# A change to a kernel

A Trainium2 kernel in Tile. Each change is traced through the code before it is run; then its result is given, and at the end why.

## The inputs

From the reference program:

~~~python
D_MODEL = 1024
BATCH = 1
SEQ = 512
DEPTH = 2
DEC_BATCH = 8
DEC_SEQ = 1
PAST_LEN = 256
PAGE_SIZE = 128
N_A_LAYERS = DEPTH // 2
N_B_LAYERS = DEPTH - N_A_LAYERS
POOL_WINDOWS = (2, 4, 8, 16)
N_POOL_GROUPS = len(POOL_WINDOWS)
POOL_GROUP_DIM = D_MODEL // N_POOL_GROUPS
POOL_BUF = max(POOL_WINDOWS) - 1
N_HEADS = 16
HEAD_DIM = D_MODEL // N_HEADS
N_KV_HEADS = 4
Q_PER_KV = N_HEADS // N_KV_HEADS
N_BRANCH = 3
CMP_BLOCK = 32
CMP_STRIDE = 16
CMP_HIDDEN = 2 * HEAD_DIM
SEL_BLOCK = 64
N_SELECT = 16
WINDOW = 512
D_FF = 4 * D_MODEL
Q_BLOCK = 64
RMS_EPS = 1e-6
FORCED_PRIORITY = 1e6
kernel_name = 'yoco_pool_nsa_decoder_step'
_drawn_inputs = setup_inputs
def setup_inputs(seed: int = 0) -> dict:
    key = jax.random.key(seed)
    ks = jax.random.split(key, 24)
    nrm = jax.random.normal
    f32 = jnp.float32
    n_pages = PAST_LEN // PAGE_SIZE
    n_used = DEC_BATCH * n_pages
    n_phys = n_used + n_used // 4
    win_buf = min(WINDOW, PAST_LEN)
    qg_out = N_HEADS * HEAD_DIM + N_BRANCH * N_HEADS
    kv_out = N_BRANCH * 2 * N_KV_HEADS * HEAD_DIM
    page_table = jax.random.permutation(ks[5], n_phys)[:n_used].astype(jnp.int32).reshape(DEC_BATCH, n_pages)
    return {
        'x_prompt': nrm(ks[0], (BATCH, SEQ, D_MODEL), f32),
        'x_sample': nrm(ks[1], (DEC_BATCH, DEC_SEQ, D_MODEL), f32),
        'state_pool': nrm(ks[2], (DEC_BATCH, N_A_LAYERS, POOL_BUF, D_MODEL), f32),
        'cache_kv_pages': nrm(ks[3], (n_phys, PAGE_SIZE, 2, 2, N_KV_HEADS, HEAD_DIM), f32),
        'state_win': nrm(ks[4], (DEC_BATCH, win_buf, 2, N_KV_HEADS, HEAD_DIM), f32),
        'page_table': page_table,
        'norm_mix': 1.0 + 0.02 * nrm(ks[6], (DEPTH, D_MODEL), f32),
        'norm_mlp': 1.0 + 0.02 * nrm(ks[7], (DEPTH, D_MODEL), f32),
        'w_up': nrm(ks[8], (DEPTH, D_MODEL, D_FF), f32) * D_MODEL ** -0.5,
        'w_down': nrm(ks[9], (DEPTH, D_FF, D_MODEL), f32) * D_FF ** -0.5,
        'pool_w': nrm(ks[10], (N_A_LAYERS, N_POOL_GROUPS, POOL_GROUP_DIM, POOL_GROUP_DIM), f32) * POOL_GROUP_DIM ** -0.5,
        'pool_scale': 1.0 + 0.02 * nrm(ks[11], (N_A_LAYERS, D_MODEL), f32),
        'norm_kv': 1.0 + 0.02 * nrm(ks[12], (D_MODEL,), f32),
        'w_kv': nrm(ks[13], (D_MODEL, kv_out), f32) * D_MODEL ** -0.5,
        'cmp_pe': 0.1 * nrm(ks[14], (2, CMP_BLOCK, HEAD_DIM), f32),
        'cmp_w1': nrm(ks[15], (2, CMP_BLOCK * HEAD_DIM, CMP_HIDDEN), f32) * (CMP_BLOCK * HEAD_DIM) ** -0.5,
        'cmp_w2': nrm(ks[16], (2, CMP_HIDDEN, HEAD_DIM), f32) * CMP_HIDDEN ** -0.5,
        'w_qg': nrm(ks[17], (N_B_LAYERS, D_MODEL, qg_out), f32) * D_MODEL ** -0.5,
        'b_gate': 0.01 * nrm(ks[18], (N_B_LAYERS, N_BRANCH * N_HEADS), f32),
        'w_o': nrm(ks[19], (N_B_LAYERS, N_HEADS * HEAD_DIM, D_MODEL), f32) * (N_HEADS * HEAD_DIM) ** -0.5,
        'norm_final': 1.0 + 0.02 * nrm(ks[20], (D_MODEL,), f32),
    }
def setup_inputs(seed=0):
    import zlib
    import numpy as np
    out = dict(_drawn_inputs(seed))
    spreads = {}
    factors = {'norm_mix': 2.694,
     'pool_scale': 3.758,
     'norm_kv': 23.396,
     'b_gate': 200.0,
     'norm_final': 24.924,
     'norm_mlp': 8.0,
     'cmp_pe': 47.126,
     'cache_kv_pages': 8.0}
    for name, (base, spread) in spreads.items():
        noise = np.random.default_rng([zlib.crc32(name.encode()), seed]).standard_normal(out[name].shape)
        drawn = base * np.exp(spread * noise) if base else spread * noise
        out[name] = jnp.asarray(drawn.astype(out[name].dtype))
    for name, factor in factors.items():
        out[name] = (out[name] * factor).astype(out[name].dtype)
    return out
~~~

## The kernel

This version passes the check below. Parts that the changes do not touch are left out, as marked.

~~~python
from contextlib import ExitStack
import numpy as np
import concourse.bass as bass
import concourse.tile as tile
from concourse import mybir
from concourse._compat import with_exitstack
F32 = mybir.dt.float32
F32R = mybir.dt.float32r
I32 = mybir.dt.int32
AF = mybir.ActivationFunctionType
OP = mybir.AluOpType
AX = mybir.AxisListType
PSUM = bass.MemoryType.PSUM
P = 128
D = 1024
KT = D // P
SEQ = 512
NB = 8
TOK = SEQ + NB
HN = TOK // 2
FF = 4096
NH = 16
HD = 64
NG = 4
NR = 4
EPS = 1e-6
MASK = -1.0e30
FLOOR = -1.0e29
CMASK = -1.0e33
KC = (32, 0)
PW = P + 1
WINDOWS = (2, 4, 8, 16)
SLOPES = [float(np.exp2(np.float32(-0.5 * (h + 1)))) for h in range(NH)]
# ... lines 34 to 59 left out
    for qt in range(4):
# ... lines 61 to 63 left out
    row = np.arange(P)
    rg, rb, rr = row // 32, (row // 4) % 8, row % 4
# ... lines 66 to 68 left out
    same = rb[:, None] == cbb[None, :]
# ... lines 70 to 85 left out
_CONST = ["ident", "band", "sband", "dist", "cmpd", "sampb", "samps", "idx"]
@with_exitstack
def tile_step(ctx, tc, I, O):
    nc = tc.nc
    V, S, G, T = nc.vector, nc.scalar, nc.gpsimd, nc.tensor
    def f(ap):
        return ap.bitcast(F32)
    def pool(name, bufs=1, **kw):
        return tc.tile_pool(name=name, bufs=bufs, reuse_waits="tile", **kw)
# ... lines 95 to 99 left out
    def bank(tag="aux", bufs=4):
        return ps.tile([P, 512], F32, name=tag, tag=tag, bufs=bufs)
    ident = const.tile([P, P], F32, name="ident")
    nc.sync.dma_start(ident, I["ident"])
    ones = const.tile([P, P], F32, name="ones")
    V.memset(ones, 1.0)
    later = []
    def load_w(parts):
        raw = wp.tile([P, KT, 256], F32, name="wraw", tag="wraw", bufs=3)
        for dst, src in parts(raw):
            nc.sync.dma_start(dst, src)
        if later:
            with tc.issue_after(nc.cur_bb.bb.instructions[-1]):
                later.pop(0)()
        return raw
    def split_w(raw_ap, m=P, eng=None):
        hi = wp.tile([P, KT, P], F32R, name="whi", tag="whi", bufs=4)
        lo = wp.tile([P, KT, P], F32R, name="wlo", tag="wlo", bufs=4)
        h_, l_ = hi[:, :, :m], lo[:, :, :m]
        if len(raw_ap.shape) == 4:
            a = raw_ap.shape[2]
            h_ = h_.rearrange("p k (a c) -> p k a c", a=a)
            l_ = l_.rearrange("p k (a c) -> p k a c", a=a)
        S.activation(h_, raw_ap, AF.Copy)
        (eng or V).tensor_tensor(l_, raw_ap, f(h_), OP.subtract)
        return hi, lo
# ... lines 126 to 143 left out
    def new_stream():
        xpool.close()
        t = xpool.enter_context(pool("x", side="right")).tile([P, KT, TOK], F32, name="xT")
        xT[:] = [t[:, k] for k in range(KT)]
        return t
    xTt = new_stream()
    def rsqrt(r, a, tmp):
        S.activation(r, a, AF.Sqrt)
        V.reciprocal(r, r)
        V.tensor_tensor(tmp, r, r, OP.mult)
        V.tensor_tensor(tmp, tmp, a, OP.mult)
        V.tensor_scalar(tmp, tmp, -0.5, 1.5, OP.mult, OP.add)
        V.tensor_tensor(r, r, tmp, OP.mult)
    def add_square(tp, sqacc, k):
        if k == 0:
            S.activation(sqacc[0], xT[0], AF.Square)
        else:
            t = tp.tile([P, TOK], F32, name="sq", tag="sq", bufs=2)
            S.activation(t, xT[k], AF.Square)
            if k < KT - 1:
                G.tensor_tensor(sqacc[0], sqacc[0], t, OP.add)
            else:
                sqacc.append(t)
    def mean_tok(sqacc):
        b = bank()
        a = const.tile([P, 5], F32, name="ma", tag="ma", bufs=2)
# ... lines 170 to 179 left out
    def spread(dst, r, tp):
        dg = tp.tile([P, TOK], F32, name="dg", tag="sq", bufs=2)
        for i in range(5):
            n = P if i < 4 else NB
            V.tensor_scalar(dg[:, i * P : i * P + n], ident[:, :n], r[:, i : i + 1], None, OP.mult)
        b, b2 = bank(), bank()
        T.matmul(b, ones, dg[:, :SEQ], start=True, stop=True)
        T.matmul(b2[:, :NB], ones[:NB], dg[:NB, SEQ:], start=True, stop=True)
        S.activation(dst[:, :SEQ], b, AF.Copy)
        V.tensor_copy(dst[:, SEQ:], b2[:, :NB])
    def new_x():
        return [act.tile([P, KT, TOK], F32R, name=n, tag=n) for n in ("xh", "xl")]
    def split_x(gcol, tiles=None):
        xht, xlt = tiles or new_x()
        out = []
        for k in range(KT):
            xh, xl = xht[:, k], xlt[:, k]
            S.activation(xh, xT[k], AF.Copy, scale=gcol[:, k : k + 1])
            V.scalar_tensor_tensor(xl, xT[k], gcol[:, k : k + 1], f(xh), OP.mult, OP.subtract)
            out.append((xh, xl))
        return out
    gT = const.tile([P, 56], F32, name="gT")
    kcS = const.tile([P, 2, P], F32, name="kcS")
    vcS = const.tile([P, 2 * P], F32, name="vcS")
    idx = const.tile([P, 48], I32, name="idx")
    sumd = dram.tile([P, 2, 512], F32, name="sumd")
    w2 = const.tile([P, 2, HD], F32, name="w2")
    def silu(e, z, acc, bias):
        V.tensor_scalar(z, acc, bias, -80.0, OP.add, OP.max)
        S.activation(e, z, AF.Exp, scale=-1.0)
        G.tensor_scalar(e, e, 1.0, 1.0, OP.add, OP.mult)
        V.reciprocal(e, e)
        G.tensor_tensor(z, z, e, OP.mult)
    w1v = I["cmp_w1"].rearrange("k (b t p) m -> t p k b m", b=2, p=P)
    def load_w1(tp, t):
        w1 = tp.tile([P, 2, 2, P], F32, name="w1", tag="w1", bufs=2)
        for kv in range(2):
            nc.scalar.dma_start(w1[:, kv], w1v[t, :, kv])
        return w1
    def compress_samples(tp):
# ... lines 220 to 223 left out
        def load(t):
            gat = tp.tile([P, 2, 512], F32, name="gat", tag="gat", bufs=2)
            for a2 in range(2):
                c = 2 * t + a2
                G.indirect_dma_start(gat[:, a2], None, cache512, bass.IndirectOffsetOnAxis(ap=idx[:, c : c + 1], axis=0))
            loaded[t] = (load_w1(tp, t), gat)
# ... lines 230 to 232 left out
        for t in range(8):
# ... lines 234 to 236 left out
            perm = tp.tile([P, 8, 2, HD], F32, name="perm", tag="perm", bufs=1)
            V.tensor_copy(perm, gat.rearrange("p a (h d) -> p h a d", h=8))
            oh = tp.tile([P, 2, 513], F32R, name="oh", tag="oh", bufs=1)
            ol = tp.tile([P, 2, 513], F32R, name="ol", tag="ol", bufs=1)
            for o_ in (oh, ol):
                S.activation(o_[:, :, 512:513], ones[:, :2].unsqueeze(2), AF.Copy, scale=0.0)
            wh = tp.tile([P, 2, 2, P], F32R, name="w1h", tag="w1h", bufs=1)
            wl = tp.tile([P, 2, 2, P], F32R, name="w1l", tag="w1l", bufs=1)
            S.activation(wh, w1, AF.Copy)
            V.tensor_tensor(wl, w1, f(wh), OP.subtract)
            yield
            for kv in range(2):
                b = bank()
                for h in range(4):
                    T.transpose(b[:, h * P : (h + 1) * P], perm[:, kv * 4 + h].rearrange("p a d -> p (a d)"), ident)
                S.activation(oh[:, kv, :512], b, AF.Copy)
                V.tensor_tensor(ol[:, kv, :512], b, f(oh[:, kv, :512]), OP.subtract)
                yield
# ... lines 255 to 261 left out
        out = tp.tile([P, 2, 512], F32, name="sums", tag="perm", bufs=1)
        for kv in range(2):
            S.activation(out[:, kv], acc[kv], AF.Copy)
        nc.gpsimd.dma_start(sumd, out)
    def finish_samples(tp, pebias, sums):
        hid = tp.tile([P, 2, 512], F32, name="hid")
        for kv in range(2):
            silu(sums[:, kv], hid[:, kv], sums[:, kv], pebias[:, kv : kv + 1])
            yield
        b = bank()
        for g in range(NG):
            gp, par = g // 2, g % 2
            T.matmul(
                b[par * HD : (par + 1) * HD, gp * P : (gp + 1) * P], w2[:, 0], hid[:, 0, g * P : (g + 1) * P],
                start=True, stop=True,
            )
        V.tensor_copy(kcS.rearrange("p a b -> p (a b)"), b[:, :256])
        yield
        b = bank()
        for g in range(NG):
            T.matmul(b[:, g * HD : (g + 1) * HD], hid[:, 1, g * P : (g + 1) * P], w2[:, 1], start=True, stop=True)
        V.tensor_copy(vcS, b[:, :256])
    def compress_prompt(tp, opP, kst, vcP):
        sums = tp.tile([P, 2, 512], F32, name="sums")
        nc.gpsimd.dma_start(sums, sumd)
        per = tp.tile([32, P], F32, name="per")
        nc.scalar.dma_start(per, I["cmp_pe"].rearrange("k (t a) d -> (k t) (a d)", a=2))
        b = bank()
        T.transpose(b[:, :32], per, ident[:32, :32])
        V.tensor_copy(opP[:, :, :, P:].rearrange("p k t b -> p k b t"), b[:, :32].rearrange("p (k b t) -> p k b t", k=2, b=2))
        acc = bank()
        for t in range(8):
            w1 = load_w1(tp, t)
            for kv in range(2):
                for b2 in range(2):
                    T.matmul(
                        acc[:, kv * PW : (kv + 1) * PW], w1[:, kv, b2], opP[:, kv, t, b2 : b2 + PW],
                        start=(t == 0 and kv == 0 and b2 == 0), stop=(t == 7 and b2 == 1), skip_group_check=True,
                    )
            yield
        pebias = tp.tile([P, 2], F32, name="pebias")
        for kv in range(2):
            V.tensor_copy(pebias[:, kv : kv + 1], acc[:, kv * PW + P : (kv + 1) * PW])
        hid = tp.tile([P, 2, P], F32, name="hidP")
        e = tp.tile([P, P], F32, name="silu_eP")
        for kv in range(2):
            silu(e, hid[:, kv], acc[:, kv * PW : kv * PW + P], pebias[:, kv : kv + 1])
        yield
        b = bank()
        for half in range(2):
            T.matmul(b[half * HD : (half + 1) * HD, :P], w2[:, 0], hid[:, 0], start=True, stop=True, skip_group_check=True)
        for g in range(NG):
            kh, kl = kst[g][0]
            S.activation(kh[:, :32], b[:, g * 32 : (g + 1) * 32], AF.Copy)
            V.tensor_tensor(kl[:, :32], b[:, g * 32 : (g + 1) * 32], f(kh[:, :32]), OP.subtract)
        yield
        b = bank()
        for g in range(NG):
            T.matmul(b[:32, g * HD : (g + 1) * HD], hid[:, 1, g * 32 : g * 32 + 32], w2[:, 1], start=True, stop=True)
        V.tensor_copy(vcP, b[:32, :256].rearrange("p (g d) -> p g d", g=NG))
        yield
        yield from finish_samples(tp, pebias, sums)
    class Steps:
        def __init__(self, gen, skip=0):
            self.gen, self.skip = gen, skip
        def __call__(self, n=1):
            for _ in range(n):
                if self.skip:
                    self.skip -= 1
                    continue
                if self.gen is not None and next(self.gen, self) is self:
                    self.gen = None
        def rest(self):
            while self.gen is not None:
                self.skip = 0
                self()
    with pool("st") as st:
        xt = []
        rows = st.tile([56, P], F32, name="rows")
        sband = st.tile([P, 4, NB], F32, name="sband")
        band = st.tile([P, 2, 4, 144], F32, name="band")
        for i in range(4):
            t = st.tile([P, D], F32, name=f"xt{i}")
            nc.sync.dma_start(t, I["x_prompt"][0, i * P : (i + 1) * P, :])
            xt.append(t)
            if i == 0:
                for r0, v in ((0, "norm_mix"), (16, "norm_mlp"), (32, "norm_kv"), (40, "norm_final"), (48, "pool_scale")):
                    src = I[v] if len(I[v].shape) == 1 else I[v].rearrange("a c -> (a c)")
                    n = src.shape[0] // P
                    nc.sync.dma_start(rows[r0 : r0 + n, :], src.rearrange("(a c) -> a c", c=P))
                nc.sync.dma_start(band[:, 0], I["band"].rearrange("p (a g c) -> a p g c", a=2, g=4)[0])
            if i == 1:
                nc.sync.dma_start(band[:, 1], I["band"].rearrange("p (a g c) -> a p g c", a=2, g=4)[1])
                nc.sync.dma_start(sband, I["sband"].rearrange("p (g c) -> p g c", g=4))
        xs = st.tile([NB, D], F32, name="xs")
        nc.gpsimd.dma_start(xs, I["x_sample"].rearrange("b t d -> (b t) d"))
        gbc = st.tile([P, D], F32, name="gbc")
        nc.gpsimd.dma_start(gbc[:NB], I["norm_mix"][0].unsqueeze(0).broadcast_to([NB, D]))
        us = st.tile([P, D], F32, name="us")
        nc.sync.dma_start(us[8:128, :], I["state_pool"].rearrange("b a j d -> (b a j) d"))
        pw = load_w(lambda r: [(r.rearrange("p (g k) m -> p g k m", g=4), I["pool_w"][0].rearrange("g (k p) m -> p g k m", p=P))])
        nc.gpsimd.dma_start(gbc[96:128], I["norm_mix"][0].unsqueeze(0).broadcast_to([32, D]))
        pg = st.tile([P, 1], I32, name="pg")
# ... lines 365 to 367 left out
        idf = st.tile([P, 48], F32, name="idf")
        nc.gpsimd.dma_start(idf, I["idx"])
        ss = st.tile([P, 5], F32, name="ss")
        V.memset(ss, 1.0)
        rst = st.tile([P, 5], F32, name="rst")
        rtmp = st.tile([P, 5], F32, name="rtmp")
        bands = []
        for n, tiles in ((P, (0, 1)), (P, (2, 3)), (NB, (4,))):
            for i in tiles:
                t = xt[i] if i < 4 else xs
                junk = st.tile([P, D], F32, name="junk", tag="junk", bufs=2)
                S.activation(junk[:n], t, AF.Square, accum_out=ss[:n, i : i + 1])
            c = slice(tiles[0], tiles[-1] + 1)
            V.tensor_scalar(ss[:n, c], ss[:n, c], 1.0 / D, EPS, OP.mult, OP.add)
            rsqrt(rst[:n, c], ss[:n, c], rtmp[:n, c])
            for i in tiles:
                if i < 4:
                    bi = st.tile([P, 4, 144], F32, name=f"band{i}")
                    V.tensor_scalar(bi, band[:, min(i, 1)], rst[:, i : i + 1], None, OP.mult)
                    bands.append(bi)
                else:
                    G.tensor_scalar(us[:NB], xs, rst[:NB, 4:5], 1.0, OP.mult, OP.mult)
                    G.tensor_tensor(us[:NB], us[:NB], gbc[:NB], OP.mult)
        psx = bank()
        for k in range(KT):
            T.transpose(psx[:, k * NB : (k + 1) * NB], xs[:, k * P : (k + 1) * P], ident[:NB, :NB])
        V.tensor_copy(xTt[:, :, SEQ:], psx[:, :64].rearrange("p (k c) -> p k c", k=KT))
        b = bank()
        T.transpose(b[:, :56], rows, ident[:56, :56])
        V.tensor_copy(gT, b[:, :56])
        for i in range(4):
            for hf in range(2):
                b = bank()
                for k in range(4):
                    T.transpose(b[:, k * P : (k + 1) * P], xt[i][:, (hf * 4 + k) * P : (hf * 4 + k + 1) * P], ident)
                dst = xTt[:, hf * 4 : hf * 4 + 4, i * P : (i + 1) * P]
                V.tensor_copy(dst, b.rearrange("p (k c) -> p k c", k=4))
        dh = st.tile([P, KT, TOK], F32R, name="dh")
        dl = st.tile([P, KT, TOK], F32R, name="dl")
# ... lines 407 to 413 left out
        for half in range(2):
# ... lines 415 to 435 left out
        sqacc = [st.tile([P, TOK], F32, name="sqacc")]
# ... lines 437 to 439 left out
        u3 = st.tile([P, D], F32, name="junk", tag="junk", bufs=2)
# ... lines 441 to 443 left out
        nc.gpsimd.dma_start(O["pool_sample"][:, 0, 14, :], us[:NB])
        later.append(lambda: nc.sync.dma_start(O["pool_sample"][:, 0, 0:14, :], I["state_pool"][:, 0, 1:15, :]))
        pgf = st.tile([P, 2], F32, name="pgf")
        V.tensor_scalar(pgf[:, 0:1], pg, 256.0, None, OP.mult)
        V.tensor_scalar(pgf[:, 1:2], pg, 512.0, None, OP.mult)
        V.tensor_scalar(idx[:, 0:16], idf[:, 0:16], pgf[:, 0:1], None, OP.add)
        V.tensor_scalar(idx[:, 16:48], idf[:, 16:48], pgf[:, 1:2], None, OP.add)
    def mlp(layer, xs, mean, filler=None, done=None):
        wu = I["w_up"][layer].rearrange("(k p) (c m) -> c p k m", p=P, m=256)
        wd = I["w_down"][layer].rearrange("(c k p) (j m) -> c j p k m", p=P, k=KT, m=256)
        with pool(f"mlp{layer}") as mp:
            V.reciprocal(mean, mean)
            rstd2 = mp.tile([P, TOK], F32, name="rstd2")
            spread(rstd2, mean, mp)
            yacc = mp.tile([P, KT, TOK], F32, name="yacc")
            sqacc = [mp.tile([P, TOK], F32, name="sqacc")]
            steps = Steps(filler(mp) if filler else None, 8)
            hs, raws = {}, {}
            def up(c, tiles):
                hs.setdefault(c, [])
                for i in tiles:
                    if i % 2 == 0:
                        raws["up"] = load_w(lambda r: [(r, wu[c * 4 + i // 2])])
                    hi, lo = split_w(raws["up"][:, :, (i % 2) * P : (i % 2 + 1) * P])
                    o = dense(hi, lo, xs)
                    r = mp.tile([P, TOK], F32, name="relu", tag="relu", bufs=2)
                    for n in range(2):
                        S.activation(r[:, n * HN : (n + 1) * HN], o[n][:, :HN], AF.Relu)
                    hh = mp.tile([P, TOK], F32R, name="hh", tag="hh", bufs=10)
                    hl = mp.tile([P, TOK], F32R, name="hl", tag="hl", bufs=10)
                    S.activation(hh, r, AF.Square)
                    V.tensor_tensor(r, r, r, OP.mult)
                    V.tensor_tensor(hl, r, f(hh), OP.subtract)
                    hs[c].append((hh, hl))
                    steps()
            def down(c):
                mean2 = None
                for j in range(4):
                    raw = load_w(lambda r: [(r, wd[c, j])])
                    for mm in range(2):
                        m = j * 2 + mm
# ... lines 485 to 487 left out
                        for n in range(2):
                            hn = slice(n * HN, (n + 1) * HN)
                            if c == 0:
                                S.activation(y[:, hn], o[n][:, :HN], AF.Copy)
                            elif c < 3:
                                V.tensor_tensor(y[:, hn], o[n][:, :HN], y[:, hn], OP.add)
                            else:
                                if n == 0:
                                    t = mp.tile([P, TOK], F32, name="relu", tag="relu", bufs=2)
                                V.tensor_tensor(t[:, hn], o[n][:, :HN], rstd2[:, hn], OP.mult)
                                V.tensor_tensor(xT[m][:, hn], y[:, hn], t[:, hn], OP.add)
                        if c == 2:
                            V.tensor_tensor(y, y, rstd2, OP.mult)
                            G.tensor_tensor(y, y, xT[m], OP.add)
                        if c == 3:
                            add_square(mp, sqacc, m)
# ... lines 504 to 514 left out
            S.activation(const.tile([P, 1], F32, name="warm", tag="warm", bufs=2), f(hs[3][7][0][:, 0:1]), AF.Sqrt)
            mean2 = down(3)
            steps.rest()
            return mean2
    for b_ in range(NB):
        later.append(
            lambda b_=b_: nc.sync.dma_start(O["win_sample"][b_, 0:255], I["state_win"][b_, 1:256])
        )
    mean1 = mlp(0, x1, mean0, compress_samples)
    with pool("at") as ap_:
        kst = [
            [[ap_.tile([P, KC[br] + SEQ], F32R, name=f"kst{g}{br}{i}") for i in range(2)] for br in range(2)]
            for g in range(NG)
        ]
        kS = ap_.tile([P, 2, 2, NB], F32, name="kS")
        vT = ap_.tile([P, 2, 2, 4, P], F32, name="vT")
        vnew = ap_.tile([NB, 4, P], F32, name="vnew")
        vcP = ap_.tile([32, NG, HD], F32, name="vcP")
        gate = ap_.tile([P, 4, 48], F32, name="gate")
        gS = ap_.tile([P, 3], F32, name="gS")
        rstdd = dram.tile([P, TOK], F32, name="rstdd")
        with pool("at1") as p1:
            opP = p1.tile([P, 2, 8, P + 2], F32, name="opP")
            with pool("at2") as p2:
                xtiles = new_x()
                xa = split_x(gT[:, 32:40], xtiles)
                r = p2.tile([P, 5], F32, name="r")
                rt = p2.tile([P, 5], F32, name="rt")
                rsqrt(r, mean1, rt)
                rstd = p2.tile([P, TOK], F32, name="rstd")
                spread(rstd, r, p2)
                nc.gpsimd.dma_start(rstdd, rstd)
                steps = Steps(compress_prompt(p2, opP, kst, vcP), 4)
                def scaled(dst, o, r, m=P):
                    for n in range(2):
                        sl = slice(n * HN, (n + 1) * HN)
                        V.tensor_tensor(dst[:m, sl], o[n][:m, :HN], r[:m, sl], OP.mult)
                wk = I["w_kv"].rearrange("(k p) (c m) -> c p k m", p=P, m=256)
                kvp = O["kv_rows_prompt"].rearrange("b (i p) r k g d -> p (b i) (r k g d)", p=P)
                wnp = O["win_prompt"].rearrange("b (i p) k g d -> p (b i) (k g d)", p=P)
                for mt in range(12):
                    br, kv, gp = mt // 4, (mt // 2) % 2, mt % 2
                    if mt % 4 == 0:
                        kvS = p2.tile([NB, 4, P], F32, name="kvS", tag="kvS", bufs=1)
                    if mt % 2 == 0:
                        raw = load_w(lambda r: [(r, wk[mt // 2])])
                    hi, lo = split_w(raw[:, :, gp * P : (gp + 1) * P])
                    o = dense(hi, lo, xa)
                    t = p2.tile([P, TOK], F32, name="kvt", tag="kvt", bufs=2)
                    scaled(t, o, rstd)
                    if br and kv == 0:
                        V.tensor_copy(kS[:, br - 1, gp], t[:, SEQ:])
                        for par in range(2):
                            hs_ = slice(par * HD, (par + 1) * HD)
                            kh, kl = [k[:, KC[br - 1] :] for k in kst[gp * 2 + par][br - 1]]
                            for half, eng in ((par, V), (1 - par, G)):
                                h2 = slice(half * HD, (half + 1) * HD)
                                S.activation(kh[h2], t[hs_, :SEQ], AF.Copy)
                                eng.tensor_tensor(kl[h2], t[hs_, :SEQ], f(kh[hs_]), OP.subtract)
                    b = bank()
                    for i in range(4):
                        T.transpose(b[:, i * P : (i + 1) * P], t[:, i * P : (i + 1) * P], ident)
                    if br and kv:
                        tm = vT[:, br - 1, gp]
                    else:
                        tm = p2.tile([P, 4, P], F32, name="tm", tag="tm", bufs=2)
                    S.activation(tm, b.rearrange("p (i c) -> p i c", i=4), AF.Copy)
                    if br < 2:
                        nc.sync.dma_start(kvp[:, :, mt * P : (mt + 1) * P], tm)
                    else:
                        nc.sync.dma_start(wnp[:, :, (mt - 8) * P : (mt - 7) * P], tm)
                    b = bank()
                    T.transpose(b[:NB, :P], t[:, SEQ:], ident)
                    S.activation(kvS[:, mt % 4], b[:NB, :P], AF.Copy)
                    if br and kv:
                        V.tensor_copy(vnew[:, (br - 1) * 2 + gp], b[:NB, :P])
                    if br == 0:
                        for par in range(2):
                            src = t[par * HD : (par + 1) * HD, :SEQ].rearrange("p (s t a) -> p t a s", t=8, a=2)
                            g = gp * 2 + par
                            for a2 in range(2):
                                dst = opP[a2 * HD : (a2 + 1) * HD, kv, :, g * 32 : (g + 1) * 32]
                                if a2:
                                    V.tensor_copy(dst, src[:, :, a2, :])
                                else:
                                    S.activation(dst, src[:, :, a2, :], AF.Copy)
                    if mt % 4 == 3:
                        if br < 2:
                            dst = O["kv_rows_sample"][:, 0, br].rearrange("b k g d -> b (k g d)")
                        else:
                            dst = O["win_sample"][:, 255].rearrange("b k g d -> b (k g d)")
                        nc.sync.dma_start(dst, kvS.rearrange("p a b -> p (a b)"))
# ... lines 607 to 609 left out
                spill = dram.tile([P, KT, TOK], F32, name="spill")
                nc.sync.dma_start(spill, xTt)
                raw = load_w(lambda r: [(r[:, :, :48], wq[:, 1024:].rearrange("(k p) c -> p k c", p=P))])
                hi, lo = split_w(raw[:, :, :48], 48)
                o = dense(hi, lo, xa, m=48)
                zg = p2.tile([P, TOK], F32, name="zg", tag="kvt", bufs=2)[:48]
                bg = p2.tile([48, 1], F32, name="bg")
                nc.sync.dma_start(bg, I["b_gate"].rearrange("a c -> c a"))
                scaled(zg, o, rstd, 48)
                V.tensor_scalar(zg, zg, bg, -80.0, OP.add, OP.max)
                S.activation(zg, zg, AF.Exp, scale=-1.0)
                b = bank()
                for i in range(4):
# ... lines 623 to 627 left out
                gs8 = p2.tile([NB, 48], F32, name="gs8")
# ... lines 629 to 636 left out
        qst = [[aq_.tile([P, SEQ], F32R, name=f"qst{g}{r}") for r in range(NR)] for g in range(NG)]
        cache256 = I["cache_kv_pages"].rearrange("n t r k h d -> (n t r k) (h d)")
        swin = I["state_win"].rearrange("b (s a) k h d -> (b s) a k (h d)", a=16)
        def rows4(br, kv, c):
            t = aq_.tile([P, 4, 256], F32, name="rw", tag="rw", bufs=3)
            if br == 0:
                for a2 in range(4):
                    pos = 16 + kv * 16 + c * 4 + a2
                    G.indirect_dma_start(
                        t[:, a2], None, cache256, bass.IndirectOffsetOnAxis(ap=idx[:, pos : pos + 1], axis=0)
                    )
            else:
                nc.sync.dma_start(t, swin[:, c * 4 : (c + 1) * 4, kv])
            return t
        ahead = [rows4(0, 0, c) for c in range(3)]
        qall = aq_.tile([P, 2, HD], F32, name="qall")
        V.memset(qall, 0.0)
        def queries(tp, gp, rstd8):
            for rp in range(2):
                def parts(raw):
                    out = []
                    rv = raw.rearrange("p k (a c) -> p k a c", a=2)
                    for par in range(2):
                        c0 = (gp * 2 + par) * 256 + rp * P
                        out.append((rv[:, :, par], wq[:, c0 : c0 + P].rearrange("(k p) c -> p k c", p=P)))
                    return out
                raw = load_w(parts).rearrange("p k (a c) -> p k a c", a=2)
                for rr in range(2):
# ... lines 665 to 667 left out
                    t = tp.tile([P, TOK], F32, name="ppT", tag="ppT", bufs=4)
# ... lines 669 to 679 left out
        def attend_samples(tp):
            samps = sp.tile([P, NB + P], F32, name="samps")
# ... lines 682 to 684 left out
            first = [True]
            def pv(gp, lhsT, rhs, last=False):
                T.matmul(
                    po[:, gp * HD : (gp + 1) * HD], lhsT, rhs[:, gp * HD : (gp + 1) * HD], start=first[0], stop=last,
                    skip_group_check=True,
                )
                first[0] = False
            def qk(out, rhs):
                for gp in range(2):
                    T.matmul(out[gp * HD : (gp + 1) * HD], qall[:, gp], rhs(gp), start=True, stop=True, skip_group_check=True)
            def weigh(tiles, mx, gcol):
                nm = sp.tile([P, 1], F32, name="nm", tag="nm", bufs=2)
                V.tensor_reduce(nm, mx, AX.X, OP.max, negate=True)
                sm = sp.tile([P, 2], F32, name="sm", tag="sm", bufs=2)
# ... lines 699 to 707 left out
            def biased(out, b, bias, mx):
                V.tensor_tensor_reduce(out, b, bias, scale=1.0, scalar=FLOOR, op0=OP.add, op1=OP.max, accum_out=mx)
            b = bank()
            qk(b[:, :P], lambda gp: kcS[:, gp])
            pc = sp.tile([P, P], F32, name="pc")
            mx = sp.tile([P, 5], F32, name="mx", tag="mx", bufs=2)
# ... lines 714 to 716 left out
            for br in range(2):
                s = wp.tile([P, 2048], F32, name="sS", tag="wraw", bufs=3)
                sn = sp.tile([P, NB], F32, name="sN", tag="sN", bufs=2)
                mx = sp.tile([P, 5], F32, name="mx", tag="mx", bufs=2)
                for c in range(4):
                    rk = ahead.pop(0) if ahead else rows4(br, 0, c)
                    kt_ = tp.tile([P, 2, 512], F32, name="ktc", tag="ktc", bufs=1)
                    for gp in range(2):
                        b = bank()
                        for a2 in range(4):
                            T.transpose(b[:, a2 * P : (a2 + 1) * P], rk[:, a2, gp * P : (gp + 1) * P], ident)
                        if gp:
                            V.tensor_copy(kt_[:, gp], b)
                        else:
                            S.activation(kt_[:, gp], b, AF.Copy)
                    b = bank()
                    qk(b, lambda gp: kt_[:, gp])
                    cs = slice(c * 512, (c + 1) * 512)
                    sb = sp.tile([P, 512], F32, name="sb", tag="sb", bufs=1)
                    nc.sync.dma_start(sb, I["sampb"][:, cs])
                    biased(s[:, cs], b, sb, mx[:, c : c + 1])
                    yield
                    if br == 0 and c == 0:
                        b = bank()
                        T.transpose(b[:, :P], pc, ident)
                        pcT = sp.tile([P, P], F32, name="pcT")
                        V.tensor_copy(pcT, b[:, :P])
                        for gp in range(2):
                            pv(gp, vcS[:, gp * P : (gp + 1) * P], pcT)
                b = bank()
                qk(b[:, :NB], lambda gp: kS[:, br, gp])
                biased(sn, b[:, :NB], samps[:, :NB], mx[:, 4:5])
                weigh([s, sn], mx, gS[:, br + 1 : br + 2])
                yield
                for c in range(4):
                    rv = rows4(br, 1, c)
                    b = bank()
                    for a2 in range(4):
                        c0 = (c * 4 + a2) * P
                        T.transpose(b[:, a2 * P : (a2 + 1) * P], s[:, c0 : c0 + P], ident)
                    pT = sp.tile([P, 512], F32, name="pT", tag="pT", bufs=2)
                    S.activation(pT, b, AF.Copy)
                    for a2 in range(4):
                        for gp in range(2):
                            pv(gp, rv[:, a2, gp * P : (gp + 1) * P], pT[:, a2 * P : (a2 + 1) * P])
                    yield
                b = bank()
                T.transpose(b[:NB, :P], sn, ident)
                pn = sp.tile([NB, P], F32, name="pn", tag="pn", bufs=2)
                V.tensor_copy(pn, b[:NB, :P])
                for gp in range(2):
                    pv(gp, vnew[:, br * 2 + gp], pn, last=(br == 1 and gp == 1))
            for gp in range(2):
                for par in range(2):
                    hs_ = slice(par * HD, (par + 1) * HD)
                    src = po[hs_, gp * HD + par * 32 : gp * HD + par * 32 + 32].rearrange("p (b r) -> p r b", r=4)
                    dh = ot[0][hs_, gp * 4 : gp * 4 + 4, SEQ:]
                    dl = ot[1][hs_, gp * 4 : gp * 4 + 4, SEQ:]
                    S.activation(dh, src, AF.Copy)
                    V.tensor_tensor(dl, src, f(dh), OP.subtract)
        sp = late.enter_context(pool("sa"))
        with pool("pa") as pp_:
            dist = pp_.tile([P, SEQ], F32, name="dist")
            nc.sync.dma_start(dist, I["dist"])
            pcs = wp.tile([P, 4, NH, 32], F32, name="pcs", tag="wraw", bufs=3)
            cmpd = pp_.tile([P, 4, 32], F32, name="cmpd")
            nc.sync.dma_start(cmpd, I["cmpd"].rearrange("p (q n) -> p q n", q=4))
            units, outs, cmx = {}, {}, {}
            count, heap = [0], [None]
            half = NH // 2
            def compressed(gp, qt):
                hh_ = slice(gp * half, (gp + 1) * half)
                pc = pcs[:, qt, hh_]
                sm = cmx.pop((gp, qt))
                G.tensor_tensor(pc, pc, sm.unsqueeze(2).broadcast_to([P, half, 32]), OP.subtract)
                S.activation(pc, pc, AF.Exp)
                V.tensor_reduce(sm, pc, AX.X, OP.add)
                V.tensor_scalar(sm, sm, 1e-30, None, OP.max)
                V.reciprocal(sm, sm)
                gv = gate[:, qt].rearrange("p (h c) -> p h c", c=3)
                V.tensor_tensor(sm, sm, gv[:, hh_, 0], OP.mult)
                G.tensor_tensor(pc, pc, sm.unsqueeze(2).broadcast_to([P, half, 32]), OP.mult)
            def scores(g, qt, br):
                ks, qs = kst[g], qst[g]
                gp, w = g // 2, (qt + 1) * P
                cuts = [0, w] if w + KC[br] <= 512 else [0, w // 2, w]
                nh = len(cuts) - 1
                mx = pp_.tile([P, NR, 2], F32, name="pmx", tag="pmx", bufs=8)[:, :, :nh]
                if br == 0 and g % 2 == 0:
                    cmx[gp, qt] = pp_.tile([P, half], F32, name="csm", tag="csm", bufs=3)
                st_ = []
                for r in range(NR):
                    h = g % 2 * NR + r
                    per = (8, 4, 2, 2)[qt]
                    if h % per == 0:
                        tag = ("whi", "wlo")[count[0] % 2]
                        count[0] += 1
                        heap[0] = wp.tile([P, per, 1024 // per], F32, name="s", tag=tag, bufs=4)
                    s = heap[0][:, h % per, :w]
                    slope = SLOPES[g * 4 + r]
                    for c in range(nh):
                        b = bank("mm")
                        k0, k1 = cuts[c] + (KC[br] if c else 0), cuts[c + 1] + KC[br]
                        for i in range(2):
                            T.matmul(
                                b[:, : k1 - k0], qs[r][:, qt * P : (qt + 1) * P], ks[br][i][:, k0:k1],
                                start=(i == 0), stop=(i == 1),
                            )
                        n0 = 0 if c else KC[br]
                        V.tensor_tensor_reduce(
                            s[:, cuts[c] : cuts[c + 1]], b[:, n0 : k1 - k0],
                            dist[:, 384 - qt * P + cuts[c] : 384 - qt * P + cuts[c + 1]], scale=slope, scalar=FLOOR,
                            op0=OP.add, op1=OP.max, accum_out=mx[:, r, c : c + 1],
                        )
                        if n0:
                            V.tensor_tensor_reduce(
                                pcs[:, qt, g * NR + r], b[:, :n0], cmpd[:, qt], scale=slope, scalar=FLOOR,
                                op0=OP.add, op1=OP.max, accum_out=cmx[gp, qt][:, h : h + 1],
                            )
                    st_.append(s)
                units[g, qt, br] = (st_, mx)
            def weights(g, qt, br):
                st_, mx = units[g, qt, br]
                nm = pp_.tile([P, NR], F32, name="pnm", tag="pnm", bufs=6)
                sm = pp_.tile([P, NR], F32, name="psm", tag="psm", bufs=6)
                if mx.shape[2] == 1:
                    V.tensor_scalar(nm, mx[:, :, 0], -1.0, None, OP.mult)
                else:
                    V.tensor_reduce(nm, mx, AX.X, OP.max, negate=True)
                for r in range(NR):
                    S.activation(st_[r], st_[r], AF.Exp, bias=nm[:, r : r + 1], accum_out=sm[:, r : r + 1])
                V.tensor_scalar(sm, sm, 1e-30, None, OP.max)
                V.reciprocal(sm, sm)
                for r in range(NR):
                    c = (g * 4 + r) * 3 + br + 1
                    (V if r == 3 else G).tensor_scalar(
                        st_[r], st_[r], sm[:, r : r + 1], gate[:, qt, c : c + 1], OP.mult, OP.mult
                    )
            def values(gp, qt, br):
                sts = [units.pop((gp * 2 + par, qt, br))[0] for par in range(2)]
                if br == 0:
                    outs["o"] = bank()
                o = outs["o"]
                def product(lhsT, pTs, start, stop):
                    for par in range(2):
                        T.matmul(
                            o[par * HD : (par + 1) * HD], lhsT(par), pTs[par], start=start, stop=stop,
                            skip_group_check=True,
                        )
                if br == 1:
                    pTs = []
                    for par in range(2):
                        b = bank()
                        for r in range(NR):
                            T.transpose(b[:32, r * P : (r + 1) * P], pcs[:, qt, (gp * 2 + par) * 4 + r], ident)
                        pT = pp_.tile([P, TOK], F32, name="ppT", tag="ppT", bufs=4)[:32, :512]
                        if par:
                            V.tensor_copy(pT, b[:32])
                        else:
                            S.activation(pT, b[:32], AF.Copy)
                        pTs.append(pT)
                    product(lambda par: vcP[:, gp * 2 + par], pTs, False, False)
                for kt in range(qt + 1):
                    pTs = []
                    for par in range(2):
                        b = bank()
                        for r in range(NR):
                            T.transpose(b[:, r * P : (r + 1) * P], sts[par][r][:, kt * P : (kt + 1) * P], ident)
                        pT = pp_.tile([P, TOK], F32, name="ppT", tag="ppT", bufs=4)[:, :512]
                        if par:
                            V.tensor_copy(pT, b)
                        else:
                            S.activation(pT, b, AF.Copy)
                        pTs.append(pT)
                    product(lambda par: vT[:, br, gp, kt, par * HD : (par + 1) * HD], pTs, br == 0 and kt == 0, br == 1 and kt == qt)
                if br == 1:
                    src = o.rearrange("p (r q) -> p r q", r=NR)
                    dh = ot[0][:, gp * 4 : gp * 4 + 4, qt * P : (qt + 1) * P]
                    dl = ot[1][:, gp * 4 : gp * 4 + 4, qt * P : (qt + 1) * P]
                    S.activation(dh, src, AF.Copy)
                    V.tensor_tensor(dl, src, f(dh), OP.subtract)
            order = [(gp, qt, br) for gp in range(2) for qt in ((0, 1, 2, 3), (3, 2, 1, 0))[gp] for br in range(2)]
            def unit(u):
                gp, qt, br = u
                for par in range(2):
                    scores(gp * 2 + par, qt, br)
                    weights(gp * 2 + par, qt, br)
                if br == 0:
                    compressed(gp, qt)
            steps = Steps(attend_samples(pp_))
            rstd8 = pp_.tile([P, 2, 512], F32, name="ktc", tag="ktc", bufs=1)
            rstd8 = rstd8.rearrange("p a b -> p (a b)")[:, :TOK]
            nc.sync.dma_start(rstd8, rstdd)
            V.tensor_scalar(rstd8, rstd8, 0.125, None, OP.mult)
            Steps(queries(pp_, 0, rstd8)).rest()
            qsteps = Steps(queries(pp_, 1, rstd8))
            qsteps(1)
            unit(order[0])
# ... lines 915 to 930 left out
        sqacc = [op_.tile([P, TOK], F32, name="sqacc")]
        wo = I["w_o"][0].rearrange("(gp par r d) (c m) -> c par d gp r m", gp=2, par=2, r=4, m=256)
        for j in range(4):
            def parts(raw):
                rv = raw.rearrange("p (g r) m -> p g r m", g=2)
                return [(rv[par * HD : (par + 1) * HD, gp], wo[j, par, :, gp]) for par in range(2) for gp in range(2)]
            raw = load_w(parts)
            for mm in range(2):
# ... lines 939 to 941 left out
                for n in range(2):
                    xs_ = xT[m][:, n * HN : (n + 1) * HN]
                    V.tensor_tensor(xs_, o[n][:, :HN], xs_, OP.add)
                add_square(op_, sqacc, m)
        x2 = split_x(gT[:, 24:32])
# ... lines 947 to 949 left out
    y = fp.tile([P, 4, D], F32, name="y")
    ys = fp.tile([NB, D], F32, name="ys")
    def token_major(mp, m):
        c = slice(m * P, (m + 1) * P)
        xg = mp.tile([P, TOK], F32, name="xg", tag="xg", bufs=2)
        S.activation(xg, xT[m], AF.Copy, scale=gT[:, 40 + m : 41 + m])
        b = bank()
        for i in range(4):
            T.transpose(b[:, i * P : (i + 1) * P], xg[:, i * P : (i + 1) * P], ident)
        S.activation(y[:, :, c], b.rearrange("p (i c) -> p i c", i=4), AF.Copy)
        b = bank()
        T.transpose(b[:NB, :P], xg[:, SEQ:], ident)
        S.activation(ys[:, c], b[:NB, :P], AF.Copy)
    mean3 = mlp(1, x2, mean2, done=token_major)
    r = fp.tile([P, 5], F32, name="fr")
    rt = fp.tile([P, 5], F32, name="frt")
# ... lines 966 to 976 left out
_INS = [
# ... lines 978 to 981 left out
_OUTS = {
# ... lines 983 to 991 left out
def kernel(**inputs):
# ... lines 993 to 995 left out
    arrays, I, O = {}, {}, {}
    given = {name: np.ascontiguousarray(inputs[name]) for name in _INS}
    given.update(_constants())
    for name, a in given.items():
        arrays[f"in_{name}_dram"] = a
        I[name] = nc.dram_tensor(f"in_{name}_dram", a.shape, mybir.dt.from_np(a.dtype), kind="ExternalInput").ap()
    for name, shape in _OUTS.items():
        O[name] = nc.dram_tensor(f"out_{name}_dram", shape, F32, kind="ExternalOutput").ap()
# ... lines 1004 to 1008 left out
~~~

## The check

Each version is built for the chip and then run in the instruction-level simulator with its race detector on. The run must end, and the outputs must be finite and agree with the reference within bounds. A version can fail by a data race, a semaphore race, a deadlock, NaN or inf, wrong values, a read of memory that it has not written, or a refusal by the build. The simulator fills memory that was never written with NaN and refuses most reads of bytes that still belong to an earlier tile. Tile gives a tile its slot at its first write; tiles of one tag take their slots in the order in which the code first writes them, while other ready work may be reordered; a deadlock over slots is found when the kernel is built.

## Change 1, to the kernel above

~~~diff
--- before.py
+++ after.py
@@ -317,8 +317,12 @@
         yield
         b = bank()
         for g in range(NG):
-            T.matmul(b[:32, g * HD : (g + 1) * HD], hid[:, 1, g * 32 : g * 32 + 32], w2[:, 1], start=True, stop=True)
-        V.tensor_copy(vcP, b[:32, :256].rearrange("p (g d) -> p g d", g=NG))
+            for r in range(NR):
+                T.matmul(
+                    b[r * 32 : (r + 1) * 32, g * HD : (g + 1) * HD], hid[:, 1, g * 32 : g * 32 + 32], w2[:, 1],
+                    start=True, stop=True, skip_group_check=True,
+                )
+        V.tensor_copy(vcP, b[:, :256].rearrange("p (g d) -> p g d", g=NG))
         yield
         yield from finish_samples(tp, pebias, sums)
     class Steps:
@@ -529,7 +533,7 @@
         kS = ap_.tile([P, 2, 2, NB], F32, name="kS")
         vT = ap_.tile([P, 2, 2, 4, P], F32, name="vT")
         vnew = ap_.tile([NB, 4, P], F32, name="vnew")
-        vcP = ap_.tile([32, NG, HD], F32, name="vcP")
+        vcP = ap_.tile([P, NG, HD], F32, name="vcP")
         gate = ap_.tile([P, 4, 48], F32, name="gate")
         gS = ap_.tile([P, 3], F32, name="gS")
         rstdd = dram.tile([P, TOK], F32, name="rstdd")
@@ -864,18 +868,19 @@
                             skip_group_check=True,
                         )
                 if br == 1:
-                    pTs = []
+                    b = bank()
                     for par in range(2):
-                        b = bank()
-                        for r in range(NR):
-                            T.transpose(b[:32, r * P : (r + 1) * P], pcs[:, qt, (gp * 2 + par) * 4 + r], ident)
-                        pT = pp_.tile([P, TOK], F32, name="ppT", tag="ppT", bufs=4)[:32, :512]
-                        if par:
-                            V.tensor_copy(pT, b[:32])
-                        else:
-                            S.activation(pT, b[:32], AF.Copy)
-                        pTs.append(pT)
-                    product(lambda par: vcP[:, gp * 2 + par], pTs, False, False)
+                        h = (gp * 2 + par) * NR
+                        T.transpose(b[:, par * P : (par + 1) * P], pcs[:, qt, h : h + NR].rearrange("p r n -> p (r n)"), ident)
+                    pT = pp_.tile([P, TOK], F32, name="ppT", tag="ppT", bufs=4)[:, : 2 * P]
+                    S.activation(pT, b[:, : 2 * P], AF.Copy)
+                    for r in range(NR):
+                        q4 = slice(r * 32, (r + 1) * 32)
+                        for par in range(2):
+                            T.matmul(
+                                o[par * HD : (par + 1) * HD, r * P : (r + 1) * P], vcP[q4, gp * 2 + par],
+                                pT[q4, par * P : (par + 1) * P], start=False, stop=False, skip_group_check=True,
+                                                            )
                 for kt in range(qt + 1):
                     pTs = []
                     for par in range(2):
~~~

### Trace

1. The diff, hunk by hunk.
- Hunk 1 (`compress_prompt`): the matmul per `g` becomes four, writing `b[r*32:(r+1)*32, g*64:(g+1)*64]` of one "aux" bank. The copy into `vcP` reads `b[:, :256]`.
- Hunk 2: `vcP` in pool "at" goes from `[32, 4, 64]` to `[128, 4, 64]`.
- Hunk 3 (`values`, `br == 1`): one "aux" bank instead of two, two transposes of `pcs[:, qt, h:h+4]` instead of eight, one "ppT" tile `[:, :256]` instead of two, and eight matmuls into `o` from `vcP[q4]` and `pT[q4]` with `start=False`.

2. Hunk 1, shapes. `hid[:, 1, g*32 : g*32+32]` is K=128, M=32, and `w2[:, 1]` is N=64. Trip g=0, r=0 writes partitions 0-31, columns 0-63. Trip g=1, r=2 writes partitions 64-95, columns 64-127. Trip g=3, r=3 writes partitions 96-127, columns 192-255. The 16 blocks cover `b[:, :256]` exactly, so `V.tensor_copy(vcP, ...)` reads only written words. Each quadrant holds the same `[32, 256]` data.

3. Hunk 1, legality. The outputs start at 0, 32, 64 and 96. The Trainium skill, "TensorE: Matmul & The Clock Gate", states that a tile's row position comes from the partition where `lhsT` and `rhs` start. Its column position comes from where the output starts, at 0/32/64/96, and a column tile writes partitions 32j to 32j+32. All four outputs fit. The operands span all 128 rows, so these matmuls are column tiles only.

4. Hunk 1, written-bits. Does `start=True` on g=1 spoil g=0? It clears the bits of the bank on quadrant r, not the data. Every matmul here has `start=True, stop=True` and nothing accumulates afterwards, so each block keeps its product.

5. Hunk 2, space. `vcP` takes 4 × 64 × 4 = 1024 bytes per partition before and after, because a 32-partition tile reserves its bytes on all partitions. The changed lines leave `product(lambda par: vcP[...])` removed, so the only printed reader is the new matmul.

6. Hunk 3, transposes. For gp=0: par=0 gives h=0, par=1 gives h=4. For gp=1, par=1, h=12 and heads 12-15 stay inside NH=16. `pcs[:, qt, h:h+4]` is 4 × 32 contiguous floats, so `"p r n -> p (r n)"` merges to `[128, 128]`. The output `b[:, par*128:(par+1)*128]` has partition r×32+n and column q. Both halves are written before `S.activation(pT, b[:, :256], AF.Copy)`, which is a ScalarE read of PSUM into SBUF and is legal. `pcs` is written by `scores` and `compressed` at `br == 0`, and the read stands at the same place as the old one, tracked on the same tile.

7. Hunk 3, arithmetic. The old product gave `o[par*64+d, r*128+q] += Σn vcP[n, g, d] · p[q, g*4+r, n]`. The new trip (r, par) uses `vcP[r*32+n, g, d]`, a copy by step 2, and `pT[r*32+n, par*128+q]`, which is `p[q, h+r, n]` with h = g×4. It writes the same rows and columns. The indices agree.

8. Hunk 3, accumulation. `o = outs["o"]` is opened at `br == 0`. There `product(..., br == 0 and kt == 0, ...)` writes `o[0:64]` and `o[64:128]` over all 512 columns with `start=True`. That sets the bits on all four quadrants and all columns. The new `start=False` matmuls therefore add. No first matmul touches that bank between them.

9. Hunk 3, slots. "aux" has `bufs=4`. `o` holds one slot, and the new block takes one where the old took two. `b` is released after the ScalarE copy, which needs one "ppT" slot of four. That `pT` is released after eight matmuls that wait only on `pT`, `vcP` and `o`. Demand on both tags falls, so these lines add no slot cycle. The removed block takes with it the VectorE copy and its wait on the second bank, and both tiles involved are gone.

10. Hunk 3, tile positions of the eight matmuls. K=32, M=64, N=128.
- r=0, par=0: rows 0-31, out partitions 0-63, columns 0-127.
- r=0, par=1: rows 0-31, out partitions 64-127, columns 0-127.
- r=1, par=0: rows 32-63, out partitions 0-63, columns 128-255.
- r=2, par=0: rows 64-95, out partitions 0-63, columns 256-383.
- r=3, par=1: rows 96-127, out partitions 64-127, columns 384-511.
`vcP[q4]` and `pT[q4]` start on the same partition, at 0, 32, 64 or 96, and the outputs start at 0 or 64. These match the positions of step 3, so the printed operands are legal.

11. Do these matmuls meet in one bank? `o` is `[128, 512]` fp32, which is 2 KiB per partition, one bank. Trips (r=0, par=0) and (r=1, par=0) use row tiles 0 and 32, and both write quadrants 0 and 1 of that bank. The same holds for every pair of r at equal par. The Trainium skill, "PSUM — Partial Sum Buffer", states that column tiles may share a bank on disjoint partitions. Different row tiles may not access one bank at the same time, and software must synchronise them. It records the collision error for such writes into one bank and quadrant at four or more fp32 columns. Each write here has 128 columns, and disjoint columns do not avoid a collision.

12. Does anything order them? The tensor engine page named in step 3 states that matmuls start and end in program order. It also states that matmuls in distinct row groups run concurrently, starting about 4 ns apart. Program order thus does not keep r=0 and r=1 apart in time. The eight matmuls are neighbours on TensorE, and all become ready on the single write of `pT`. Their output ranges are disjoint. Tile gives two TensorE instructions queue order only, and that is not enough across row tiles. No line in the hunk adds a wait, and `skip_group_check=True` adds no wait. In the old block both matmuls used rows 0-31 with column positions 0 and 64, which is the permitted case. The new block has four row tiles writing one bank with nothing between them.

13. When is it met? `order` starts (0,0,0), (0,0,1), so the first `values` call with `br == 1` reaches it. The loop calling `values` (lines 915 to 930) is left out. The conflict is within one call and does not depend on that loop.

14. Weighing. Hunks 1 and 2 close on shapes, bits and space. Hunk 3 is right in indices, accumulation and slots. One fault remains: TensorE writes from row tiles 0, 32, 64 and 96 into the single bank `o`, unordered on every schedule. A refusal at build for the same pattern is possible, but no printed line shows one. The forecast is a PSUM bank conflict reported as a data race, at the first `br == 1` call of `values`.

Verdict before the run: it fails with a data race (chance of passing: 14 in 100).

### Result

The version failed with a data race.

~~~text
PsumBankConflict: PSUM bank conflict (core 0): PE WRITE(aux_6753) and the earlier PE WRITE(aux_6753) both use PSUM bank 0, partitions 0-31, and nothing orders them: the earlier instruction is PE instruction #4645 and engine PE is only synchronized with PE instructions through #4636. PSUM collision: two Tensor Engine matmuls from different row tiles (stationary operands at SBUF partitions 0 and 32, tiling mode 32x64) write the same PSUM bank quadrant (partitions 0-63 and 0-63) without ordering. The PE array runs different row tiles of one tiling mode concurrently; on trn2 this is NRT error 1004 (PSUM_COLLISION) at 4 or more fp32 columns per matmul and silently wrong sums at 1-2 columns.
Prior Instruction I-6875 :  PE Matmult wait:S[Activation_49]>=400 out=[dt.float32@aux_6753_set:[[512, 64], [1, 128]]] in=[dt.float32@ppT_6873_set:[[520, 32], [1, 128]], dt.float32@vcP_4839_set:[[256, 32], [1, 64]]] start_tensor_calc=False stop_tensor_calc=False tile_size=(32, 64) tile_position=(0, 0) 
Current Instruction I-6877 :  PE Matmult out=[dt.float32@aux_6753_set+128:[[512, 64], [1, 128]]] in=[dt.float32@ppT_6873_set+16640:[[520, 32], [1, 128]], dt.float32@vcP_4839_set+8192:[[256, 32], [1, 64]]] start_tensor_calc=False stop_tensor_calc=False tile_size=(32, 64) tile_position=(32, 0) 
~~~

## Trying a fix

Step 12 found this fault: the message's tiles (0, 0) and (32, 0) are trips r=0 and r=1 at par=0, both writing quadrants 0 and 1 of `o`. Full-height matmuls over zero-padded weights remove the row tiles, keeping two transposes and replicated `vcP`.

~~~diff
--- before.py
+++ after.py
@@ -873,12 +873,18 @@
                         h = (gp * 2 + par) * NR
                         T.transpose(b[:, par * P : (par + 1) * P], pcs[:, qt, h : h + NR].rearrange("p r n -> p (r n)"), ident)
-                    pT = pp_.tile([P, TOK], F32, name="ppT", tag="ppT", bufs=4)[:, : 2 * P]
-                    S.activation(pT, b[:, : 2 * P], AF.Copy)
-                    for r in range(NR):
-                        q4 = slice(r * 32, (r + 1) * 32)
-                        for par in range(2):
-                            T.matmul(
-                                o[par * HD : (par + 1) * HD, r * P : (r + 1) * P], vcP[q4, gp * 2 + par],
-                                pT[q4, par * P : (par + 1) * P], start=False, stop=False, skip_group_check=True,
+                    pTs = []
+                    for par in range(2):
+                        pT = pp_.tile([P, TOK], F32, name="ppT", tag="ppT", bufs=4)[:, :512]
+                        V.memset(pT, 0.0)
+                        for r in range(NR):
+                            q4 = slice(r * 32, (r + 1) * 32)
+                            dst, src = pT[q4, r * P : (r + 1) * P], b[q4, par * P : (par + 1) * P]
+                            if par:
+                                V.tensor_copy(dst, src)
+                            else:
+                                S.activation(dst, src, AF.Copy)
+                        pTs.append(pT)
+                    product(
+                        lambda par: vcP[:, gp * 2 + par], pTs, False, False,
                                                             )
                 for kt in range(qt + 1):
~~~

Both products now use all 128 rows and column tiles 0 and 64 on disjoint quadrants. Rows outside block r are zero against finite `vcP` copies, so the sums stay right. Every word of `pT[:, :512]` is written. Two "ppT" tiles of four slots match the old block, and one "aux" bank replaces two, so no space is added. The remaining risk is a slot wait around the new memsets or a second hidden fault; both look small. Chance of passing: 90 in 100.

The patched version passed the check.

The pass confirms that full-height matmuls over zero-padded `pT` end the conflict and give right values; the patched version was not run on a chip. It cures the fault, since no row tiles remain in this product. It keeps the two transposes, the single "aux" bank and the replicated `vcP`, and gives up the 32-row matmuls, the single "ppT" tile and the single copy, for two tiles, two memsets and eight copies.

## Why change 1 failed

The deciding rule is in the message and in the Trainium skill, "PSUM — Partial Sum Buffer": different row tiles of one tiling mode may not write one bank and quadrant at once, and software must order them. In the kernel before change 1 both matmuls of this product took operands from partitions 0-31, one row tile, writing disjoint partitions of `o`.

A chip would be harmed too (not run): that page records error 1004 at four or more fp32 columns, and each write has 128.

The trace in hindsight. The forecast was right. Steps 11 and 12 decided it, and both hold: the pair of writes and the missing order between them are what the message reports. The result settles the doubt of step 14: the build accepted the pattern, including the tile positions of steps 3 and 10, and found no slot cycle. Step 13 rested the conflict on one call of `values` and needed nothing of the left-out loop. The first run stopped at the conflict, before any comparison with the reference. The patched version agreed with it, which bears out the replicated `vcP` and the head order of the two transposes. The eight 32-row matmuls of steps 7 and 8 are gone from it, so their own sums were never compared.

To carry over. When a change slices matmul operands at partitions 0, 32, 64 and 96 to use a small K, list each matmul's operand start partition and its output bank and quadrants. Different row tiles that write one bank and quadrant with no wait between them can collide even on disjoint columns, and TensorE queue order does not separate them.
